# SBUF layout reordered, with a smaller single-row scratch buffer for the sum-of-squares passes

A Trainium2 kernel in raw Bass, reviewed for correctness before it was run.

## The reference

~~~python
import jax, jax.numpy as jnp
from jax import lax
import numpy as np
D_MODEL = 2048
BATCH = 1
SEQ = 256
DEPTH = 1
CHUNK = 64
N_MEM = 256
MIX_WIDTH = D_MODEL
W_A = MIX_WIDTH // 2
G_A = 8
GA_DIM = W_A // G_A
SGU_BLOCK = 128
W_B = MIX_WIDTH - W_A
H_B = 8
DH_B = W_B // H_B
Q_BLOCK = 128
X_HEADS = 4
X_DH = D_MODEL // X_HEADS
D_FF = 5632
EPS = 1e-6
kernel_name = "hybrid_sgu_stickbreak_macaron_block"
def rmsnorm(x, g):
    xf = x.astype(jnp.float32)
    y = xf * lax.rsqrt(jnp.mean(xf * xf, axis=-1, keepdims=True) + EPS)
    return (y * g.astype(jnp.float32)).astype(x.dtype)
def layernorm(x, g, b):
    xf = x.astype(jnp.float32)
    mu = jnp.mean(xf, axis=-1, keepdims=True)
    var = jnp.mean(jnp.square(xf - mu), axis=-1, keepdims=True)
    y = (xf - mu) * lax.rsqrt(var + EPS)
    return (y * g.astype(jnp.float32) + b.astype(jnp.float32)).astype(x.dtype)
def swiglu(x, w_in, w_out):
    gate, up = jnp.split(x @ w_in, 2, axis=-1)
    return (jax.nn.silu(gate) * up) @ w_out
def spatial_gating_unit(za, ln_g, ln_b, w_s, b_s):
    bsz, seq, _ = za.shape
    u, v = jnp.split(za, 2, axis=-1)
    v = layernorm(v.reshape(bsz, seq, G_A, GA_DIM),
                  ln_g.reshape(G_A, GA_DIM), ln_b.reshape(G_A, GA_DIM))
    v = v.reshape(bsz, seq // SGU_BLOCK, SGU_BLOCK, G_A, GA_DIM)
    cidx = jnp.arange(SGU_BLOCK) // CHUNK
    mask = cidx[None, :] <= cidx[:, None]
    w = jnp.where(mask[None], w_s, jnp.zeros((), w_s.dtype))
    mixed = jnp.einsum('gts,bnsgc->bntgc', w, v) + b_s.T[:, :, None]
    return u * mixed.reshape(bsz, seq, W_A)
def stick_breaking_attention(q, k, v):
    seq = q.shape[1]
    q = q * (DH_B ** -0.5)
    outs = []
    for i in range(seq // Q_BLOCK):
        end = (i + 1) * Q_BLOCK
        q_blk = q[:, i * Q_BLOCK:end]
        k_pre, v_pre = k[:, :end], v[:, :end]
        z = jnp.einsum('bqhd,bkhd->bhqk', q_blk, k_pre).astype(jnp.float32)
        t_pos = i * Q_BLOCK + jnp.arange(Q_BLOCK)
        s_pos = jnp.arange(end)
        causal = s_pos[None, :] < t_pos[:, None]
        log_beta = jax.nn.log_sigmoid(z)
        log_1m = jnp.where(causal, jax.nn.log_sigmoid(-z), 0.0)
        rest = lax.cumsum(log_1m, axis=3, reverse=True) - log_1m
        a = jnp.where(causal, jnp.exp(log_beta + rest), 0.0)
        outs.append(jnp.einsum('bhqk,bkhd->bqhd', a.astype(v.dtype), v_pre))
    return jnp.concatenate(outs, axis=1)
def memory_cross_attention(xn, memn, w_cq, w_ckv, w_co):
    bsz, seq, _ = xn.shape
    q = (xn @ w_cq).reshape(bsz, seq, X_HEADS, X_DH) * (X_DH ** -0.5)
    k, v = jnp.split(memn @ w_ckv, 2, axis=-1)
    k = k.reshape(bsz, N_MEM, X_HEADS, X_DH)
    v = v.reshape(bsz, N_MEM, X_HEADS, X_DH)
    s = jnp.einsum('bshd,bmhd->bhsm', q, k).astype(jnp.float32)
    p = jax.nn.softmax(s, axis=-1).astype(v.dtype)
    o = jnp.einsum('bhsm,bmhd->bshd', p, v).reshape(bsz, seq, D_MODEL)
    return o @ w_co
def setup_inputs(seed: int = 0) -> dict:
    key = jax.random.key(seed)
    ks = jax.random.split(key, 32)
    f32 = jnp.float32
    def w(k, shape, fan_in):
        return jax.random.normal(k, shape, f32) * (fan_in ** -0.5)
    def gain(k, shape):
        return 1.0 + 0.05 * jax.random.normal(k, shape, f32)
    L = DEPTH
    return {
        "x": jax.random.normal(ks[0], (BATCH, SEQ, D_MODEL), f32),
        "mem": jax.random.normal(ks[1], (BATCH, N_MEM, D_MODEL), f32),
        "ffn1_norm": gain(ks[2], (L, D_MODEL)),
        "ffn1_w_in": w(ks[3], (L, D_MODEL, 2 * D_FF), D_MODEL),
        "ffn1_w_out": w(ks[4], (L, D_FF, D_MODEL), D_FF),
        "mix_norm": gain(ks[5], (L, D_MODEL)),
        "w_mix_in": w(ks[6], (L, D_MODEL, 2 * W_A + 3 * W_B), D_MODEL),
        "ln_v_gain": gain(ks[7], (L, W_A)),
        "ln_v_bias": 0.02 * jax.random.normal(ks[8], (L, W_A), f32),
        "spatial_w": w(ks[9], (L, G_A, SGU_BLOCK, SGU_BLOCK), SGU_BLOCK),
        "spatial_b": 1.0 + 0.1 * jax.random.normal(ks[10], (L, G_A, SGU_BLOCK), f32),
        "gnorm_a": gain(ks[11], (L, W_A)),
        "gnorm_b": gain(ks[12], (L, W_B)),
        "w_mix_out": w(ks[13], (L, MIX_WIDTH, D_MODEL), MIX_WIDTH),
        "cross_norm": gain(ks[14], (L, D_MODEL)),
        "mem_norm": gain(ks[15], (L, D_MODEL)),
        "w_cq": w(ks[16], (L, D_MODEL, D_MODEL), D_MODEL),
        "w_ckv": w(ks[17], (L, D_MODEL, 2 * D_MODEL), D_MODEL),
        "w_co": w(ks[18], (L, D_MODEL, D_MODEL), D_MODEL),
        "ffn2_norm": gain(ks[19], (L, D_MODEL)),
        "ffn2_w_in": w(ks[20], (L, D_MODEL, 2 * D_FF), D_MODEL),
        "ffn2_w_out": w(ks[21], (L, D_FF, D_MODEL), D_FF),
        "final_norm": gain(ks[22], (D_MODEL,)),
    }
def reference(x, mem, ffn1_norm, ffn1_w_in, ffn1_w_out, mix_norm, w_mix_in,
              ln_v_gain, ln_v_bias, spatial_w, spatial_b, gnorm_a, gnorm_b,
              w_mix_out, cross_norm, mem_norm, w_cq, w_ckv, w_co,
              ffn2_norm, ffn2_w_in, ffn2_w_out, final_norm):
    bsz, seq, _ = x.shape
    h = x
    for l in range(DEPTH):
        h = h + 0.5 * swiglu(rmsnorm(h, ffn1_norm[l]), ffn1_w_in[l], ffn1_w_out[l])
        z = rmsnorm(h, mix_norm[l]) @ w_mix_in[l]
        za = jax.nn.gelu(z[..., :2 * W_A])
        q, k, v = jnp.split(z[..., 2 * W_A:], 3, axis=-1)
        y_a = spatial_gating_unit(za, ln_v_gain[l], ln_v_bias[l], spatial_w[l], spatial_b[l])
        y_b = stick_breaking_attention(q.reshape(bsz, seq, H_B, DH_B),
                                       k.reshape(bsz, seq, H_B, DH_B),
                                       v.reshape(bsz, seq, H_B, DH_B)).reshape(bsz, seq, W_B)
        y = jnp.concatenate([rmsnorm(y_a, gnorm_a[l]), rmsnorm(y_b, gnorm_b[l])], axis=-1)
        h = h + y @ w_mix_out[l]
        h = h + memory_cross_attention(rmsnorm(h, cross_norm[l]), rmsnorm(mem, mem_norm[l]),
                                       w_cq[l], w_ckv[l], w_co[l])
        h = h + 0.5 * swiglu(rmsnorm(h, ffn2_norm[l]), ffn2_w_in[l], ffn2_w_out[l])
    return rmsnorm(h, final_norm)
_drawn_inputs = setup_inputs
def setup_inputs(seed=0):
    import zlib
    import numpy as np
    out = dict(_drawn_inputs(seed))
    spreads = {}
    factors = {'ln_v_gain': 3.582,
     'ln_v_bias': 8.0,
     'cross_norm': 8.0,
     'mem_norm': 8.0,
     'ffn2_norm': 4.025}
    for name, (base, spread) in spreads.items():
        noise = np.random.default_rng([zlib.crc32(name.encode()), seed]).standard_normal(out[name].shape)
        drawn = base * np.exp(spread * noise) if base else spread * noise
        out[name] = __import__('jax').numpy.asarray(drawn.astype(out[name].dtype))
    for name, factor in factors.items():
        out[name] = (out[name] * factor).astype(out[name].dtype)
    return out
~~~

## The kernel before

This version passed the check below.

Parts that the change does not touch are left out, as marked.

~~~python
from contextlib import ExitStack
import concourse.bass as bass
from concourse import mybir
from concourse.alu_op_type import AluOpType as ALU
P = 128
D = 2048
TOK = 256
FF = 5632
W_GROUP = 1024
HEADS_B = 8
EPS = 1e-6
CH = 512
NT = TOK // P
UK = 2
RING = 4
DC = D // CH
KT = D // P
U8 = KT // UK
FKT = FF // P
U22 = FKT // UK
WARM = 8
FJ = FF // CH
FFN1_IN = 0
FFN1_OUT = FFN1_IN + 2 * FJ * U8
MIX_IN = FFN1_OUT + DC * U22
CKV = MIX_IN + 10 * U8
MIX_OUT = CKV + 2 * DC * U8
CQ = MIX_OUT + DC * U8
CO = CQ + DC * U8
FFN2_IN = CO + DC * U8
FFN2_OUT = FFN2_IN + 2 * FJ * U8
UNITS = FFN2_OUT + DC * U22
MIX_COLS = [1024, 1536, 0, 512, 2048, 3072, 2560, 3584, 4096, 4608]
CKV_COLS = [D + CH * c for c in range(DC)] + [CH * c for c in range(DC)]
FILLS = [("x", U8), ("hid1", FJ), ("h1", DC), ("ya0", 1), ("ya1", 1), ("yb0", 1), ("yb1", 1),
         ("h2", DC), ("cq", DC), ("h3", DC), ("hid2", FJ)]
PLAIN_FILLS = ("cq",)
PE_FILLS = [("h1", 1), ("h2", 1), ("cq", DC), ("h3", 1)]
TURNS = [("hid1", FJ), ("h1", DC - 1), ("qk", 4), ("ya0", 1), ("ya1", 1), ("ck0", 1), ("yb0", 1),
         ("ck1", 1), ("yb1", 1), ("ck2", 1), ("ck3", 1), ("h2", DC - 1), ("h3", DC - 1), ("hid2", FJ)]
AUX = ["sgu0", "sgu1"]
# ... lines 42 to 44 left out
STATS = ["x", "h1", "ln0", "ln1", "mem", "ya", "yb", "h2", "h3", "out0", "out1"]
SQUARES = [("x", DC), ("h1", DC), ("mem", DC), ("ya", 2), ("yb", 2), ("h2", DC), ("h3", DC),
           ("out", DC - 1)]
GAIN_ROWS = [("ffn1_norm", 16), ("mix_norm", 16), ("gnorm_a", 8), ("gnorm_b", 8), ("cross_norm", 16),
             ("mem_norm", 16), ("ffn2_norm", 16), ("spatial_b", 8)]
GAIN_AT = {}
for _name, _rows in GAIN_ROWS:
    GAIN_AT[_name] = sum(r for _, r in GAIN_ROWS[:len(GAIN_AT)])
N_GAINS = sum(r for _, r in GAIN_ROWS)
STAGED = [("qk", 4), ("ck", DC), ("cq", DC)]
RESIDUAL = [("x", 1), ("h1", DC), ("h2", DC), ("h3", DC), ("out", DC)]
VALUES = [("bv", 2), ("cv", DC)]
# ... lines 57 to 61 left out
        n += count
    raise KeyError(name)
def split_number(name, k=0):
    return number([f for f in FILLS if f[0] not in PLAIN_FILLS], name, k)
Y_FILLS = ["ya0", "ya1", "yb0", "yb1"]
Y_AT = [(0, 4), (1, 4), (6, 4), (7, 4)]
H3_AT = [(2, 7), (3, 1), (4, 1)]
Y_GAINS = [GAIN_AT["gnorm_a"], GAIN_AT["gnorm_a"] + 4, GAIN_AT["gnorm_b"], GAIN_AT["gnorm_b"] + 4]
CO_PAIR = ([(0, u) for u in range(U8 - 2)] + [(1, u) for u in range(U8 - 2)]
           + [(0, U8 - 2), (0, U8 - 1), (1, U8 - 2), (1, U8 - 1)])
def ring_distance(u, after_long):
    if u >= RING or not after_long:
        return RING
    return U22 % RING if u < U22 % RING else U22 % RING + RING
def slot_loads(base, slot):
    n, at = 0, 0
    while at < base:
        length = U22 if FFN1_OUT <= at < MIX_IN or at >= FFN2_OUT else U8
        n += len(range(slot, length, RING))
        at += length
    return n
def encoder_block(nc, x, x_cols, mem, mem_cols, gain_cols, ws_cols, ffn1_w_in, ffn1_w_out, w_mix_in,
                  ln_v_gain, ln_v_bias, w_mix_out, w_cq, w_ckv, w_co, ffn2_w_in, ffn2_w_out,
                  final_norm, out):
    f32 = mybir.dt.float32
    f32r = mybir.dt.float32r
    ACT = mybir.ActivationFunctionType
    AX = mybir.AxisListType.X
    ctx = ExitStack()
    with ctx:
        def sb(name, shape, dt=f32, scope=ctx):
            return scope.enter_context(nc.sbuf_tensor(name, shape, dt))
        def sem(name):
            return ctx.enter_context(nc.semaphore(name))
        def stat(name):
            return STATS.index(name)
        h = sb("h", [P, NT, D])
        a_hi = sb("a_hi", [P, KT, TOK], f32r)
        a_lo = sb("a_lo", [P, KT, TOK], f32r)
        b_hi = sb("b_hi", [P, KT, TOK], f32r)
        b_lo = sb("b_lo", [P, KT, TOK], f32r)
        raw = sb("raw", [P, RING, UK, CH])
        w_hi = sb("w_hi", [P, RING, UK, CH], f32r)
        w_lo = sb("w_lo", [P, RING, UK, CH], f32r)
        stage = sb("stage", [P, NT, CH])
        memq = sb("memq", [P, NT, CH])
        junk = sb("junk", [P, NT, CH])
        row_gain = sb("row_gain", [P, 2, W_GROUP])
        ident = sb("ident", [P, P])
        tri = sb("tri", [P, P])
        ones = sb("ones", [P, P])
        later = sb("later", [P, P])
        gains = sb("gains", [P, N_GAINS])
        minus_half = sb("minus_half", [P, 8])
        sq = sb("sq", [P, stat("out0"), NT, DC])
        out_sq = sb("out_sq", [P, NT, DC + 1])
        tot = sb("tot", [P, len(STATS), 8])
        rstd = sb("rstd", [P, len(STATS), 8])
        bn = sb("bn", [P, 8, 6])
        mv = sb("mv", [P, 8, 2])
        nmax = sb("nmax", [P, NT])
        esum = sb("esum", [P, NT])
        with ExitStack() as region:
            x_t = sb("x_t", [P, KT, TOK], f32, region)
        with ExitStack() as region:
            mem_t = sb("mem_t", [P, KT, TOK], f32, region)
        with ExitStack() as region:
            hid_hi = sb("hid_hi", [P, FKT - KT, TOK], f32r, region)
            hid_lo = sb("hid_lo", [P, FKT - KT, TOK], f32r, region)
        with ExitStack() as region:
            qk_t = sb("qk_t", [P, 2 * HEADS_B, TOK], f32, region)
            uv = sb("uv", [P, NT, 2 * W_GROUP], f32, region)
            with ExitStack() as inner:
                vb = sb("vb", [P, NT, W_GROUP], f32, inner)
                z = sb("z", [P, 2, 384], f32, inner)
                sp = sb("sp", [P, 2, 384], f32, inner)
                ex = sb("ex", [P, 2, 384], f32, inner)
                ws_t = sb("ws_t", [P, 8, P], f32, inner)
            with ExitStack() as inner:
                cq_t = sb("cq_t", [P, 4, TOK], f32, inner)
                prob = sb("prob", [P, NT, TOK], f32, inner)
                prob_t = sb("prob_t", [P, NT, TOK], f32, inner)
        mem_k = qk_t
        xs = memq[:].rearrange("p t n -> p (t n)").rearrange("p (b n) -> p b n", n=P)
        bounce = nc.dram_tensor("bounce", (sum(n for _, n in TURNS), TOK, CH), f32, kind="Internal").ap()
        mem_v = uv
        final_gain = row_gain[:].rearrange("p a n -> p (a n)").rearrange("p (a n) -> p a n", a=1)
        acc = ctx.enter_context(nc.psum_tensor("acc", [P, 2 * NT, CH], f32))
        tp = ctx.enter_context(nc.psum_tensor("tp", [P, 4, TOK], f32))
        aux = ctx.enter_context(nc.psum_tensor("aux", [P, 2, CH], f32))
        aux4 = aux[:].rearrange("p a (b n) -> p (a b) n", b=2)
        w_loaded = [sem(f"w_loaded{r}") for r in range(RING)]
        w_hi_done = sem("w_hi_done")
        w_lo_done = sem("w_lo_done")
        w_used = sem("w_used")
        t_full = sem("t_full")
        sent = sem("sent")
        fetched = sem("fetched")
        turned = sem("turned")
        t_hi = sem("t_hi")
        t_read = sem("t_read")
        aux_full = sem("aux_full")
        aux_read = sem("aux_read")
        o_hi = sem("o_hi")
        x_in = [sem(f"x_in{q}") for q in range(DC)]
        first_x_in = sem("first_x_in")
        first_w_in = sem("first_w_in")
        first_hi = sem("first_hi")
        first_lo = sem("first_lo")
        x_t_in = [sem(f"x_t_in{u}") for u in range(U8)]
        mem_t_in = [sem(f"mem_t_in{q}") for q in range(DC)]
        mem_hi = sem("mem_hi")
        mem_lo = sem("mem_lo")
        gains_in = sem("gains_in")
        ln_in = sem("ln_in")
        ws_in = sem("ws_in")
        mem_in = sem("mem_in")
        fin_in = sem("fin_in")
        consts = sem("consts")
        silu_done = sem("silu_done")
        hid_done = sem("hid_done")
        staged = sem("staged")
        gelu_done = sem("gelu_done")
        val_done = sem("val_done")
        res_done = sem("res_done")
        sq_done = sem("sq_done")
        stat_in = sem("stat_in")
        stat_out = sem("stat_out")
        v_norm = sem("v_norm")
        v_affine = sem("v_affine")
        ws_done = sem("ws_done")
        ya_done = sem("ya_done")
        qk_done = sem("qk_done")
        z_done = sem("z_done")
        log_done = sem("log_done")
        sp_masked = sem("sp_masked")
        ex_done = sem("ex_done")
        exp_done = sem("exp_done")
        ex_masked = sem("ex_masked")
        yb_done = sem("yb_done")
        cq_done = sem("cq_done")
        nmax_done = sem("nmax_done")
        prob_exp = sem("prob_exp")
        prob_done = sem("prob_done")
        last_ready = sem("last_ready")
        last_done = sem("last_done")
        last_sq = sem("last_sq")
        last_scaled = sem("last_scaled")
        out_act = sem("out_act")
        out_dve = sem("out_dve")
        out_stored = sem("out_stored")
        act_self = sem("act_self")
        dve_self = sem("dve_self")
        pool_self = sem("pool_self")
        block = ctx.enter_context(nc.Block())
        def rate(u, length):
            return len(range(u % RING, length, RING))
        @block.sync
        def _(eng):
            def load(w, index, first, u, after_long=False, wait=True):
                if wait:
                    eng.wait_ge(w_lo_done, first + (u - ring_distance(u, after_long) + 1))
                elif u == 0:
                    eng.dma_start(raw[:, 0, 0], w[0, :, 0:CH]).then_inc(first_w_in, 16)
                    eng.dma_start(raw[:, 0, 1], w[0, :, CH:2 * CH]).then_inc(w_loaded[0], 16)
                    return
                eng.dma_start(raw[:, u % RING].rearrange("p k n -> p (k n)"),
                              w[bass.ds(index, 1)].rearrange("a p n -> p (a n)")
                              ).then_inc(w_loaded[u % RING], 16)
            def send(turn, src, ready, count):
                eng.wait_ge(ready, count)
                eng.dma_start(bounce[bass.ds(turn, 1)].rearrange("a (t p) n -> p (a t) n", p=P), src
                              ).then_inc(sent, 16)
            def fetch(turn, first=False):
# ... lines 236 to 238 left out
                for q in range(4):
                    eng.dma_start(xs[32 * q:32 * q + 32],
                                  bounce[bass.ds(turn, 1), :, q * P:(q + 1) * P].rearrange(
                                      "a (b j) n -> j (a b) n", j=32)).then_inc(fetched, 16)
            def chunk(w, index, base, after_long=False, late=None, early=None, first=False):
# ... lines 244 to 253 left out
            def load_x_t(u):
                eng.dma_start(x_t[:, UK * u:UK * u + UK], x_cols[:, UK * u:UK * u + UK]
                              ).then_inc(x_t_in[u], 16)
            def load_x(q):
# ... lines 258 to 260 left out
            def ffn_in(w, base, hid, late=None):
                for u in range(U8):
                    if late and u == 0:
                        send(*late)
                    if late and u == 2:
                        fetch(late[0])
                    load(w, u, base, u, wait=base != FFN1_IN or u >= RING)
                    if base == FFN1_IN:
                        if u + 1 < U8:
                            load_x_t(u + 1)
                        if u >= RING:
                            load_x(u - RING)
                chunk(w, U8, base + U8)
                with eng.Fori(1, FJ) as j:
                    chunk(w, 2 * U8 * j, base + 2 * U8 * j)
                    chunk(w, 2 * U8 * j + U8, base + 2 * U8 * j + U8, first=base == FFN1_IN,
                          late=(number(TURNS, hid) - 1 + j, stage[:], hid_done, silus[base] + j))
            silus = {FFN1_IN: 0, FFN2_IN: FJ}
            def ffn_out(w, base, hid, in_base, name):
                for u in range(U22):
                    if u == U8:
                        send(number(TURNS, hid, FJ - 1), stage[:], hid_done, silus[in_base] + FJ)
                    if u == U8 + 2:
                        fetch(number(TURNS, hid, FJ - 1))
# ... lines 285 to 295 left out
            for c in range(10):
# ... lines 297 to 299 left out
                if c == 6:
                    eng.wait_ge(sq_done, number(SQUARES, "mem", DC - 1) + 1)
                chunk(w_mix_in, U8 * c, MIX_IN + U8 * c, after_long=c == 0, late=late)
            def keys(k):
# ... lines 304 to 324 left out
            ffn_out(ffn2_w_out, FFN2_OUT, "hid2", FFN2_IN, None)
            def store(t, cols):
                eng.dma_start(out[0, t * P:(t + 1) * P, cols], h[:, t, cols]).then_inc(out_stored, 16)
            for n in range(DC):
                eng.wait_ge(out_act, n + 1)
# ... lines 330 to 335 left out
        def _(eng):
# ... lines 337 to 350 left out
            def rstd_of(name, n):
                k = stat(name)
                eng.wait_ge(stat_in, k + 1)
                eng.tensor_tensor(rstd[:, k, 0:n], tot[:, k, 0:n], minus_half[:, 0:n], ALU.pow
                                  ).then_inc(stat_out, 1)
            def affine(half):
                cols = slice(half * CH, (half + 1) * CH)
                v = uv[:, :, W_GROUP + half * CH:W_GROUP + (half + 1) * CH]
                eng.wait_ge(v_norm, half + 1)
                if half == 0:
                    eng.wait_ge(ln_in, 32)
                for t in range(NT):
                    last = eng.tensor_tensor(v[:, t], v[:, t], row_gain[:, 0, cols], ALU.mult)
                chain(last)
                for t in range(NT):
                    last = eng.tensor_tensor(v[:, t], v[:, t], row_gain[:, 1, cols], ALU.add)
                last.then_inc(v_affine, 1)
            def load_mem(q):
                if q:
                    eng.wait_ge(sq_done, number(SQUARES, "mem", q - 1) + 1)
                eng.dma_start(memq[:], mem[0, :, q * CH:(q + 1) * CH].rearrange("(t p) n -> p t n", p=P)
                              ).then_inc(mem_in, 16)
            rstd_of("x", NT)
            eng.dma_start(row_gain[:, 0], ln_v_gain[0:1, :].broadcast_to([P, W_GROUP])
                          ).then_inc(ln_in, 16)
            eng.dma_start(row_gain[:, 1], ln_v_bias[0:1, :].broadcast_to([P, W_GROUP])
                          ).then_inc(ln_in, 16)
            rstd_of("h1", NT)
# ... lines 379 to 392 left out
            eng.wait_ge(v_affine, 2)
            eng.dma_start(row_gain[:].rearrange("p a n -> p (a n)"),
                          final_norm.rearrange("(a n) -> a n", a=1).broadcast_to([P, D])
                          ).then_inc(fin_in, 16)
# ... lines 397 to 412 left out
        def _(eng):
# ... lines 414 to 416 left out
                ins.then_inc(act_self, 1)
                eng.wait_ge(act_self, steps[0])
            def split(base, n, u, length=U8, after_long=False, wait=True):
                loads = slot_loads(base, u % RING) + u // RING + rate(u, length) * n
                eng.wait_ge(w_loaded[u % RING], 16 * loads + 16)
                if wait:
                    eng.wait_ge(w_used, base + length * n + (u - ring_distance(u, after_long) + 1))
                eng.activation(w_hi[:, u % RING], raw[:, u % RING], ACT.Copy).then_inc(w_hi_done, 1)
            def fill_hi(ready, count, dst, gain=None):
                eng.wait_ge(ready, count)
                if gain is None:
                    eng.activation(dst, tp[:], ACT.Copy).then_inc(t_hi, 1)
                    return
                for i in range(4):
                    last = eng.activation(dst[:, i], tp[:, i], ACT.Copy,
                                          scale=gains[:, bass.ds(gain + i, 1)])
                last.then_inc(t_hi, 1)
            def x_hi(u):
                eng.wait_ge(x_t_in[u], 16)
                for k in range(UK * u, UK * u + UK):
                    last = eng.activation(a_hi[:, k], x_t[:, k], ACT.Copy,
                                          scale=gains[:, GAIN_AT["ffn1_norm"] + k:
                                                      GAIN_AT["ffn1_norm"] + k + 1])
                last.then_inc(t_hi, 1)
            def mem_part_hi(q):
                eng.wait_ge(mem_t_in[q], 16)
                for k in range(4 * q, 4 * q + 4):
                    last = eng.activation(b_hi[:, k], mem_t[:, k], ACT.Copy,
                                          scale=gains[:, GAIN_AT["mem_norm"] + k:
                                                      GAIN_AT["mem_norm"] + k + 1])
                last.then_inc(mem_hi, 1)
            def squares(name, n, src):
                if name != "x" or n > 0:
                    eng.wait_ge(sq_done, number(SQUARES, name) + n)
                for t in range(NT):
                    sums = out_sq[:, t] if name == "out" else sq[:, stat(name), t]
                    last = eng.activation(junk[:, t], src[:, t], ACT.Square,
                                          accum_out=sums[:, bass.ds(n, 1)])
                last.then_inc(sq_done, 1)
            def residual_squares(name, n):
                eng.wait_ge(res_done, number(RESIDUAL, name) + n + 1)
                squares(name, n, h[:, :, bass.ds(CH * n, CH)])
            def to_stage(first, acc_at, rs, free, count):
                eng.wait_ge(w_used, first + U8)
                eng.wait_ge(free, count)
                for t in range(NT):
                    last = eng.activation(stage[:, t], acc[:, NT * acc_at + t], ACT.Copy,
                                          scale=rstd[:, stat(rs), t:t + 1])
                last.then_inc(staged, 1)
            def ffn_in(base, rs, gate_first, hid, first_hi):
                def gate(j):
                    for u in range(U8):
                        split(base, 2 * j, u)
                def up(j, hid_dst=None):
                    for u in range(U8):
                        split(base, 2 * j + 1, u)
                        if u == 1 and hid_dst is not None:
                            fill_hi(turned, number(TURNS, hid) + j, hid_dst)
                        if u < DC - 1 and rs == "x" and isinstance(j, int):
                            for q in ((0, 1), (2,), (3,))[u]:
                                eng.wait_ge(x_in[q], 16)
                                squares("x", q, h[:, :, q * CH:(q + 1) * CH])
                        if u == 3:
                            eng.wait_ge(stat_out, stat(rs) + 1)
                            eng.wait_ge(w_used, base + U8 + 2 * U8 * j)
                            if not isinstance(j, int):
                                eng.wait_ge(sent, 16 * number(TURNS, hid) + 16 * j)
                            for t in range(NT):
                                last = eng.activation(stage[:, t], acc[:, t], ACT.Silu,
                                                      scale=rstd[:, stat(rs), t:t + 1])
                            last.then_inc(silu_done, 1)
                gate_first()
                up(0)
                with eng.Fori(1, DC + 1) as j:
                    gate(j)
                    up(j, first_hi[:, bass.ds(4 * j - 4, 4), :])
                with eng.Fori(DC + 1, FJ) as j:
                    gate(j)
                    up(j, hid_hi[:, bass.ds(4 * j - 4 - KT, 4), :])
            def ffn_out(base, hid, name, h_hi, gain):
                for u in range(U22):
                    split(base, 0, u, U22)
                    if u == U8 + 1:
                        fill_hi(turned, number(TURNS, hid, FJ - 1) + 1, hid_hi[:, FKT - KT - 4:FKT - KT])
                with eng.Fori(1, DC) as n:
                    for u in range(U22):
                        split(base, n, u, U22, after_long=True)
                        if u == 4:
                            eng.wait_ge(res_done, number(RESIDUAL, name) + n)
                            squares(name, n - 1, stage[:])
                        if u == U8 + 1 and h_hi is not None:
                            fill_hi(turned, number(TURNS, name) + n,
                                    h_hi[:, bass.ds(4 * n - 4, 4), :], gain - 4 + 4 * n)
            eng.dma_start(gains[:], gain_cols[:]).then_inc(gains_in, 16)
            eng.dma_start(x_t[:, 0], x_cols[:, 0]).then_inc(first_x_in, 16)
# ... lines 512 to 515 left out
            def first_gate_of_x():
                eng.wait_ge(gains_in, 16)
                for u in range(U8):
                    if u == 0:
                        eng.wait_ge(first_x_in, 16)
                        eng.activation(a_hi[:, 0], x_t[:, 0], ACT.Copy, scale=gains[:, 0:1]).then_inc(first_hi, 1)
                        eng.wait_ge(first_w_in, 16)
                        eng.activation(w_hi[:, 0, 0], raw[:, 0, 0], ACT.Copy).then_inc(first_hi, 1)
                        eng.wait_ge(x_t_in[0], 16)
                        eng.activation(a_hi[:, 1], x_t[:, 1], ACT.Copy, scale=gains[:, 1:2]).then_inc(t_hi, 1)
                        eng.wait_ge(w_loaded[0], 16)
                        eng.activation(w_hi[:, 0, 1], raw[:, 0, 1], ACT.Copy).then_inc(w_hi_done, 1)
                        continue
                    x_hi(u)
                    split(FFN1_IN, 0, u, wait=u >= RING)
            ffn_in(FFN1_IN, "x", first_gate_of_x, "hid1", b_hi)
            ffn_out(FFN1_OUT, "hid1", "h1", a_hi, GAIN_AT["mix_norm"])
            for c in range(10):
                first = MIX_IN + U8 * c
                for u in range(U8):
# ... lines 536 to 541 left out
                    if u == 2 and 1 <= c <= 4:
                        eng.wait_ge(mem_in, 16 * c)
                        squares("mem", c - 1, memq[:])
                    if u == 3 and 1 <= c <= 4:
                        if c == 1:
# ... lines 547 to 564 left out
            for c in range(2 * DC):
                first = CKV + U8 * c
                for u in range(U8):
# ... lines 568 to 571 left out
                    if (c, u) in Y_AT:
                        q = Y_AT.index((c, u))
                        fill_hi(turned, number(TURNS, Y_FILLS[q]) + 1, a_hi[:, 4 * q:4 * q + 4], Y_GAINS[q])
                    if u == 2 and c == 3:
                        eng.wait_ge(yb_done, 2)
# ... lines 577 to 589 left out
            def turned_h2_hi(n):
                fill_hi(turned, number(TURNS, "h2", n) + 1, b_hi[:, 4 * n:4 * n + 4],
                        GAIN_AT["cross_norm"] + 4 * n)
            for c in range(DC):
# ... lines 594 to 601 left out
            def exponentials(head):
                eng.wait_ge(nmax_done, head + 1)
                for t in range(NT):
                    last = eng.activation(prob[:, t], aux4[:, t], ACT.Exp, bias=nmax[:, t:t + 1],
                                          accum_out=esum[:, t:t + 1])
                last.then_inc(prob_exp, 1)
            def head_out_hi(head):
                eng.wait_ge(aux_full, AUX.index(f"o{head}") + 1)
                eng.activation(a_hi[:, 4 * head:4 * head + 4], aux4, ACT.Copy).then_inc(o_hi, 1)
            for c in range(DC):
                for u in range(U8):
# ... lines 613 to 627 left out
                    if u == 6 and c == 0:
                        fill_hi(t_full, number(PE_FILLS, "h2") + 1, b_hi[:, 3 * 4:4 * 4],
                                GAIN_AT["cross_norm"] + 3 * 4)
            def turned_h3_hi(k):
                fill_hi(turned, number(TURNS, "h3", k) + 1, b_hi[:, 4 * k:4 * k + 4],
                        GAIN_AT["ffn2_norm"] + 4 * k)
            for u in range(2 * U8):
                split(CO, 0, u)
                if u == 1:
                    exponentials(2)
                if u == 3:
                    to_stage(CQ + U8 * 3, 1, "h2", t_full, number(PE_FILLS, "cq", 2) + 1)
                if u == 4:
                    head_out_hi(2)
                if u == U8 + 1:
                    exponentials(3)
                if u == U8 + 4:
                    head_out_hi(3)
            for c in range(2, DC):
                for u in range(U8):
                    split(CO, c, u)
                    if u == 3 and c == 2:
                        residual_squares("h3", 0)
                    if u == 4:
                        residual_squares("h3", c - 1)
                    if (c, u) in H3_AT:
                        turned_h3_hi(H3_AT.index((c, u)))
            def first_gate_of_h3():
                for u in range(U8):
                    split(FFN2_IN, 0, u)
                    if (DC, u) in H3_AT:
                        turned_h3_hi(H3_AT.index((DC, u)))
                    if u == 4:
                        residual_squares("h3", DC - 1)
                    if u == 6:
                        fill_hi(t_full, number(PE_FILLS, "h3") + 1, b_hi[:, 12:16], GAIN_AT["ffn2_norm"] + 12)
            ffn_in(FFN2_IN, "h3", first_gate_of_h3, "hid2", a_hi)
            ffn_out(FFN2_OUT, "hid2", "out", None, None)
            def last_square(t, half, cols):
                eng.wait_ge(last_done, (1, 2, 3)[t + half])
                eng.activation(junk[:, t, cols], h[:, t, slice(D - CH + cols.start, D - CH + cols.stop)],
                               ACT.Square, accum_out=out_sq[:, t, DC - 1 + half:DC + half]
                               ).then_inc(last_sq, 1)
            last_square(0, 0, slice(0, CH))
            eng.wait_ge(stat_out, stat("out0") + 1)
            for n in range(DC):
                if n == DC - 1:
                    eng.wait_ge(last_scaled, 1)
                src = stage[:, 0] if n == DC - 1 else h[:, 0, n * CH:(n + 1) * CH]
                eng.activation(h[:, 0, n * CH:(n + 1) * CH], src, ACT.Copy,
                               scale=rstd[:, stat("out0"), 0:1]).then_inc(out_act, 1)
            last_square(1, 0, slice(0, CH // 2))
            last_square(1, 1, slice(CH // 2, CH))
            eng.wait_ge(stat_out, stat("out1") + 1)
            eng.wait_ge(last_scaled, 2)
            chain(eng.activation(h[:, 1, D - CH:D], stage[:, 1], ACT.Copy, scale=rstd[:, stat("out1"), 0:1]))
            eng.dma_start(out[0, P:2 * P, D - CH:D], h[:, 1, D - CH:D]).then_inc(out_stored, 16)
        @block.vector
        def _(eng):
            steps = [0]
            def chain(ins):
                steps[0] += 1
                ins.then_inc(dve_self, 1)
                eng.wait_ge(dve_self, steps[0])
            def split(u, count):
                eng.wait_ge(w_hi_done, count + 1)
                eng.tensor_tensor(w_lo[:, u % RING], raw[:, u % RING], w_hi[:, u % RING].bitcast(f32),
                                  ALU.subtract).then_inc(w_lo_done, 1)
            def fill_lo(split_fill, dst, hi, gain=None):
                eng.wait_ge(t_hi, split_fill + 1)
                if gain is None:
                    eng.tensor_tensor(dst, tp[:], hi.bitcast(f32), ALU.subtract).then_inc(t_read, 1)
                    return
                for i in range(4):
                    last = eng.scalar_tensor_tensor(
                        out=dst[:, i], in0=tp[:, i], scalar=gains[:, bass.ds(gain + i, 1)],
                        in1=hi[:, i].bitcast(f32), op0=ALU.mult, op1=ALU.subtract)
                last.then_inc(t_read, 1)
            def x_lo(u):
                eng.wait_ge(t_hi, split_number("x", u) + 1)
                for k in range(UK * u, UK * u + UK):
                    g = GAIN_AT["ffn1_norm"] + k
                    last = eng.scalar_tensor_tensor(
                        out=a_lo[:, k], in0=x_t[:, k], scalar=gains[:, g:g + 1],
                        in1=a_hi[:, k].bitcast(f32), op0=ALU.mult, op1=ALU.subtract)
                last.then_inc(t_read, 1)
            def mem_part_lo(q):
                eng.wait_ge(mem_hi, q + 1)
                for k in range(4 * q, 4 * q + 4):
                    g = GAIN_AT["mem_norm"] + k
                    last = eng.scalar_tensor_tensor(
                        out=b_lo[:, k], in0=mem_t[:, k], scalar=gains[:, g:g + 1],
                        in1=b_hi[:, k].bitcast(f32), op0=ALU.mult, op1=ALU.subtract)
                last.then_inc(mem_lo, 1)
            def turn(k, dst):
# ... lines 723 to 728 left out
            def residual(done, acc_at, n, scale=1.0):
                eng.wait_ge(w_used, done)
                cols = h[:, :, bass.ds(CH * n, CH)]
                eng.scalar_tensor_tensor(out=cols, in0=acc[:, bass.ds(NT * acc_at, NT), :], scalar=scale,
                                         in1=cols, op0=ALU.mult, op1=ALU.add).then_inc(res_done, 1)
            def mean_square(name, quarters, width):
                eng.wait_ge(sq_done, number(SQUARES, name, quarters - 1) + 1)
                k = stat(name)
                chain(eng.tensor_reduce(out=tot[:, k, 0:NT], in_=sq[:, k, :, 0:quarters], axis=AX,
# ... lines 738 to 746 left out
            def ffn_in(base, rs, gate_first, hid, first_hi, first_lo):
                def hidden(j):
                    eng.wait_ge(silu_done, silus[base] + 1 + j)
                    eng.wait_ge(w_used, base + 2 * U8 + 2 * U8 * j)
                    for t in range(NT):
                        last = eng.scalar_tensor_tensor(
                            out=stage[:, t], in0=acc[:, NT + t], scalar=rstd[:, stat(rs), t:t + 1],
                            in1=stage[:, t], op0=ALU.mult, op1=ALU.mult)
                    last.then_inc(hid_done, 1)
                def gate(j):
# ... lines 757 to 836 left out
            ffn_out(FFN1_OUT, hidden, "hid1", "h1", a_hi, a_lo, GAIN_AT["mix_norm"])
            def normalise_v(half):
                v = uv[:, :, W_GROUP + half * CH:W_GROUP + (half + 1) * CH]
                k = stat(f"ln{half}")
                eng.wait_ge(gelu_done, half + 1)
                for t in range(NT):
                    for g in range(4):
# ... lines 844 to 848 left out
                eng.tensor_scalar(tot[:, k, 0:8], mv[:, :, 1], 1.0, EPS, ALU.mult, ALU.add
                                  ).then_inc(stat_in, 1)
            def apply_v(half):
                v = uv[:, :, W_GROUP + half * CH:W_GROUP + (half + 1) * CH]
                k = stat(f"ln{half}")
# ... lines 854 to 860 left out
                last.then_inc(v_norm, 1)
            def gate_half(half):
                eng.wait_ge(aux_full, AUX.index(f"sgu{half}") + 1)
                eng.wait_ge(gelu_done, 3 + half)
                for g in range(4):
                    u = uv[:, :, (4 * half + g) * P:(4 * half + g + 1) * P]
# ... lines 867 to 1073 left out
            ffn_out(FFN2_OUT, hidden, "hid2", "out", None, None, None)
            def last_residual(t, cols):
                c = h[:, t, slice(D - CH + cols.start, D - CH + cols.stop)]
                eng.scalar_tensor_tensor(out=c, in0=acc[:, NT + t, cols], scalar=0.5, in1=c, op0=ALU.mult,
# ... lines 1078 to 1082 left out
            def last_mean_square(t, parts, squares_done):
                eng.wait_ge(sq_done, number(SQUARES, "out", DC - 2) + 1)
                eng.wait_ge(last_sq, squares_done)
                k = stat(f"out{t}")
                chain(eng.tensor_reduce(out=tot[:, k, 0:1], in_=out_sq[:, t, 0:parts], axis=AX,
# ... lines 1088 to 1105 left out
        def _(eng):
# ... lines 1107 to 1213 left out
            for c in range(10):
# ... lines 1215 to 1223 left out
                for u in range(U8):
# ... lines 1225 to 1227 left out
                    if u == 1 and 4 <= c <= 5:
                        half = c - 4
                        eng.wait_ge(v_affine, half + 1)
                        if half == 0:
                            eng.wait_ge(ws_done, 1)
# ... lines 1233 to 1373 left out
def lay_out(inputs):
# ... lines 1375 to 1385 left out
    def units(name, places):
# ... lines 1387 to 1391 left out
        return np.stack([w[u, :, :, col:col + CH].transpose(1, 0, 2).reshape(P, UK * CH)
                         for col, u in places])
    def chunks(cols, length=U8):
        return [(col, u) for col in cols for u in range(length)]
    in_cols = [side + CH * j for j in range(FJ) for side in (0, FF)]
# ... lines 1397 to 1416 left out
def kernel(**inputs):
# ... lines 1418 to 1423 left out
    for name, a in lay_out(inputs).items():
        arrays["in_" + name] = a
        args.append(nc.dram_tensor("in_" + name, a.shape, mybir.dt.from_np(a.dtype),
                                   kind="ExternalInput").ap())
    out = nc.dram_tensor("out_h", (1, TOK, D), mybir.dt.float32, kind="ExternalOutput").ap()
# ... lines 1429 to 1432 left out
~~~

## The change

The change reorganises SBUF: the small constants and statistics come first, padded by a short gap, and the large tensors follow them. The scratch output of the square activations, `junk`, shrinks from `[P, NT, CH]` to `[P, CH]` and is allocated last. Both token halves now write the same scratch, so a new semaphore `half_squared`, and a wait on `last_sq` in the tail, put those writes in order. The statistics keep their values, and SBUF is saved.

~~~diff
--- before.py
+++ after.py
@@ -94,20 +94,8 @@
         def sem(name):
             return ctx.enter_context(nc.semaphore(name))
         def stat(name):
             return STATS.index(name)
-        h = sb("h", [P, NT, D])
-        a_hi = sb("a_hi", [P, KT, TOK], f32r)
-        a_lo = sb("a_lo", [P, KT, TOK], f32r)
-        b_hi = sb("b_hi", [P, KT, TOK], f32r)
-        b_lo = sb("b_lo", [P, KT, TOK], f32r)
-        raw = sb("raw", [P, RING, UK, CH])
-        w_hi = sb("w_hi", [P, RING, UK, CH], f32r)
-        w_lo = sb("w_lo", [P, RING, UK, CH], f32r)
-        stage = sb("stage", [P, NT, CH])
-        memq = sb("memq", [P, NT, CH])
-        junk = sb("junk", [P, NT, CH])
-        row_gain = sb("row_gain", [P, 2, W_GROUP])
         ident = sb("ident", [P, P])
         tri = sb("tri", [P, P])
         ones = sb("ones", [P, P])
         later = sb("later", [P, P])
@@ -120,8 +108,20 @@
         bn = sb("bn", [P, 8, 6])
         mv = sb("mv", [P, 8, 2])
         nmax = sb("nmax", [P, NT])
         esum = sb("esum", [P, NT])
+        sb("gap", [P, 24])
+        h = sb("h", [P, NT, D])
+        a_hi = sb("a_hi", [P, KT, TOK], f32r)
+        a_lo = sb("a_lo", [P, KT, TOK], f32r)
+        b_hi = sb("b_hi", [P, KT, TOK], f32r)
+        b_lo = sb("b_lo", [P, KT, TOK], f32r)
+        raw = sb("raw", [P, RING, UK, CH])
+        w_hi = sb("w_hi", [P, RING, UK, CH], f32r)
+        w_lo = sb("w_lo", [P, RING, UK, CH], f32r)
+        stage = sb("stage", [P, NT, CH])
+        memq = sb("memq", [P, NT, CH])
+        row_gain = sb("row_gain", [P, 2, W_GROUP])
         with ExitStack() as region:
             x_t = sb("x_t", [P, KT, TOK], f32, region)
         with ExitStack() as region:
             mem_t = sb("mem_t", [P, KT, TOK], f32, region)
@@ -140,8 +140,9 @@
             with ExitStack() as inner:
                 cq_t = sb("cq_t", [P, 4, TOK], f32, inner)
                 prob = sb("prob", [P, NT, TOK], f32, inner)
                 prob_t = sb("prob_t", [P, NT, TOK], f32, inner)
+        junk = sb("junk", [P, CH])
         mem_k = qk_t
         xs = memq[:].rearrange("p t n -> p (t n)").rearrange("p (b n) -> p b n", n=P)
         bounce = nc.dram_tensor("bounce", (sum(n for _, n in TURNS), TOK, CH), f32, kind="Internal").ap()
         mem_v = uv
@@ -184,8 +185,9 @@
         gelu_done = sem("gelu_done")
         val_done = sem("val_done")
         res_done = sem("res_done")
         sq_done = sem("sq_done")
+        half_squared = sem("half_squared")
         stat_in = sem("stat_in")
         stat_out = sem("stat_out")
         v_norm = sem("v_norm")
         v_affine = sem("v_affine")
@@ -449,11 +451,12 @@
                 if name != "x" or n > 0:
                     eng.wait_ge(sq_done, number(SQUARES, name) + n)
                 for t in range(NT):
                     sums = out_sq[:, t] if name == "out" else sq[:, stat(name), t]
-                    last = eng.activation(junk[:, t], src[:, t], ACT.Square,
-                                          accum_out=sums[:, bass.ds(n, 1)])
-                last.then_inc(sq_done, 1)
+                    if t:
+                        eng.wait_ge(half_squared, number(SQUARES, name) + n + 1)
+                    eng.activation(junk[:], src[:, t], ACT.Square, accum_out=sums[:, bass.ds(n, 1)]
+                                   ).then_inc((half_squared, sq_done)[t], 1)
             def residual_squares(name, n):
                 eng.wait_ge(res_done, number(RESIDUAL, name) + n + 1)
                 squares(name, n, h[:, :, bass.ds(CH * n, CH)])
             def to_stage(first, acc_at, rs, free, count):
@@ -664,9 +667,11 @@
             ffn_in(FFN2_IN, "h3", first_gate_of_h3, "hid2", a_hi)
             ffn_out(FFN2_OUT, "hid2", "out", None, None)
             def last_square(t, half, cols):
                 eng.wait_ge(last_done, (1, 2, 3)[t + half])
-                eng.activation(junk[:, t, cols], h[:, t, slice(D - CH + cols.start, D - CH + cols.stop)],
+                if t + half:
+                    eng.wait_ge(last_sq, t + half)
+                eng.activation(junk[:, cols], h[:, t, slice(D - CH + cols.start, D - CH + cols.stop)],
                                ACT.Square, accum_out=out_sq[:, t, DC - 1 + half:DC + half]
                                ).then_inc(last_sq, 1)
             last_square(0, 0, slice(0, CH))
             eng.wait_ge(stat_out, stat("out0") + 1)
~~~

## The check

The check is the build for the chip, then a run in the instruction-level simulator with its race detector on. The run must end, and the outputs must be finite and agree with the reference within bounds. The ways it can end:

A. it passes
B. a data race: two accesses to the same memory (SBUF, PSUM or DRAM) that nothing orders, a PSUM bank conflict among them
C. a semaphore race: a wait that different increments can meet, or an increment or clear that is not ordered with a wait and can change what the wait sees
D. deadlock or hang: instructions wait on each other for ever, whether the build finds the cycle, the simulator stops, or the run times out
E. NaN or inf turns up in an output or on the way
F. wrong values: finite, but they differ from the reference by more than the check allows
G. a read of memory that was never written or still holds another tile's data, or an access out of bounds
H. the build refuses the kernel: no space, an operand or instruction that the hardware rules do not allow, or a check of the builder such as low-precision accumulation
I. the chip stops the program with an error

## The review, before the run

**Semaphore counts.** `squares` runs once per index i = `number(SQUARES, name) + n`. It now increments `half_squared` at t = 0 and `sq_done` at t = 1.
- The t = 1 pass waits for `half_squared` at i + 1, which the t = 0 pass of the same call supplies. Each call first waits for `sq_done` at its own i, as before.
- "x" with n = 0 skips the first wait, and nothing has written `junk` by then.
- In `last_square`, the calls (0,0), (1,0), (1,1) wait for none, 1, 2 on `last_sq`, which matches the increments.
- The step from "out" quarter 2 to `last_square(0, 0)` is ordered through later splits, PE, `w_used` and `last_done`.
- Both semaphores are monotonic. No hang or semaphore race is visible.

**Shapes.** `src[:, t]` is `[P, 512]` and so is `junk[:]`. In the tail, `junk[:, cols]` uses 0:512, 0:256 and 256:512. These are sound.

**Space.** The small tensors and the gap take about 4 KiB. The large ones before the regions take 16 + 64 + 48 + 4 + 4 + 8 = 144 KiB, and the largest region (`hid_hi`, `hid_lo`) takes 56 KiB. That is about 204 KiB of the roughly 208 KiB that the Trainium skill's SBUF page calls usable. The build has room.

**Place of `junk` (least trust).** The regions are overlays: each `with ExitStack() as region:` closes at once, and the next region starts at the same address. Without that reuse the old version would have needed about 300 KiB, so the memory is certainly freed at exit. `junk = sb("junk", [P, CH])` now comes after every region has closed. The first free byte is then the region base, just past `row_gain`.

`junk` takes 2048 bytes per partition, and one k row of `[.., TOK]` f32 is 1024 bytes. So `junk` covers `x_t[:, 0:2]`, `mem_t[:, 0:2]`, `hid_hi[:, 0:2]` and `qk_t[:, 0:2]` (also `mem_k`). The old `junk` was allocated before the regions and aliased none of them. Nothing in the change orders `junk` against these tensors.

By phase:
- **FFN1 in.** The "x" squares run in `up(0)`. Its split waits `w_used` at 8 + 0 - 4 + 1 = 5 units, by which time `x_t[:, 0:2]` has been read. This is harmless.
- **FFN1 out.** `squares(name, n - 1, stage[:])` runs at u = 4 of n = 1..3. `hid_hi[:, 0:2]` holds hidden rows 16 and 17, which PE needs again at u = 8 of each n. PE's previous read precedes the write through `res_done`. PE's next read follows through the later splits. So this is probably ordered, yet PE multiplies by squares: 256 of 5632 hidden features are wrong in three output chunks.
- **Mix.** `mem_t` is filled by DMA over dead `hid_hi` space. `squares("mem", c - 1, memq[:])` waits on `mem_in`, `sq_done` and `half_squared`. None of these is `mem_t_in`, which only `mem_part_hi` waits for. The ACT write to `mem_t[:, 0:2]` can therefore meet the DMA write, or DVE's `in0=mem_t[:, k]` read in `mem_part_lo`. The last "h1" quarter is a second candidate. The exact placement lies in lines left out.
- **Attention and cross attention.** The "ya", "yb" and "h2" squares write over `qk_t`/`mem_k[:, 0:2]`. Other engines fill and read these under `turned` and the like, which were never meant to cover `junk`.
- **FFN2 out.** The corruption of `hid_hi` repeats with the "out" squares.

So the version fails. A race should be reported during the run, before the outputs are compared. If every overlapping pair happens to be ordered, the values are wrong instead. The overwritten data are finite squares, so NaN is unlikely. `gap` is never read.

**Numerics.** The accumulators and gains are unchanged. Only the overlay matters.

Chances: A 6%, B 66%, C 1%, D 1%, E 2%, F 20%, G 2%, H 2%, I 0%.

Forecast: B

## The result

The version read memory that it had not written, or went out of bounds.

~~~text
RuntimeError: Attempt to read data for sbuf tensor hid_hi (id: 34) accessed memory that's potentially conflicting with
  - junk (line 93, 
~~~

## The repair

A later version passed the same check. Against the failing version:

~~~diff
--- before.py
+++ after.py
@@ -115,18 +115,19 @@
         a_lo = sb("a_lo", [P, KT, TOK], f32r)
         b_hi = sb("b_hi", [P, KT, TOK], f32r)
         b_lo = sb("b_lo", [P, KT, TOK], f32r)
         raw = sb("raw", [P, RING, UK, CH])
         w_hi = sb("w_hi", [P, RING, UK, CH], f32r)
         w_lo = sb("w_lo", [P, RING, UK, CH], f32r)
         stage = sb("stage", [P, NT, CH])
         memq = sb("memq", [P, NT, CH])
         row_gain = sb("row_gain", [P, 2, W_GROUP])
+        junk = sb("junk", [P, CH])
         with ExitStack() as region:
             x_t = sb("x_t", [P, KT, TOK], f32, region)
         with ExitStack() as region:
             mem_t = sb("mem_t", [P, KT, TOK], f32, region)
         with ExitStack() as region:
             hid_hi = sb("hid_hi", [P, FKT - KT, TOK], f32r, region)
             hid_lo = sb("hid_lo", [P, FKT - KT, TOK], f32r, region)
         with ExitStack() as region:
             qk_t = sb("qk_t", [P, 2 * HEADS_B, TOK], f32, region)
@@ -135,19 +136,18 @@
                 vb = sb("vb", [P, NT, W_GROUP], f32, inner)
                 z = sb("z", [P, 2, 384], f32, inner)
                 sp = sb("sp", [P, 2, 384], f32, inner)
                 ex = sb("ex", [P, 2, 384], f32, inner)
                 ws_t = sb("ws_t", [P, 8, P], f32, inner)
             with ExitStack() as inner:
                 cq_t = sb("cq_t", [P, 4, TOK], f32, inner)
                 prob = sb("prob", [P, NT, TOK], f32, inner)
                 prob_t = sb("prob_t", [P, NT, TOK], f32, inner)
-        junk = sb("junk", [P, CH])
         mem_k = qk_t
         xs = memq[:].rearrange("p t n -> p (t n)").rearrange("p (b n) -> p b n", n=P)
         bounce = nc.dram_tensor("bounce", (sum(n for _, n in TURNS), TOK, CH), f32, kind="Internal").ap()
         mem_v = uv
         final_gain = row_gain[:].rearrange("p a n -> p (a n)").rearrange("p (a n) -> p a n", a=1)
         acc = ctx.enter_context(nc.psum_tensor("acc", [P, 2 * NT, CH], f32))
         tp = ctx.enter_context(nc.psum_tensor("tp", [P, 4, TOK], f32))
         aux = ctx.enter_context(nc.psum_tensor("aux", [P, 2, CH], f32))
         aux4 = aux[:].rearrange("p a (b n) -> p (a b) n", b=2)
~~~

## Which parts matter

Each of these was run through the same check:

- only the part of the repair at lines 124 to 124 (from `with ExitStack() as region:`) of the failing version: was refused by the build ("ValueError: Tensor name 'junk' already used (TensorDebugInfo(tensor_name='junk', format='NC', shape=VecI64([128, 512]))) /   line 1435, in kernel: encoder_block(nc, *args, out) /   line 145, in encoder_block: junk = sb("junk", [P, CH])")

## Why

**The fault.** The line `junk = sb("junk", [P, CH])` stands after every `with ExitStack() as region:` block has closed. `sb` enters its tensor on the scope it is given, and a region's scope frees its tensors when the block ends. The regions are overlays on one base address. A tensor allocated on `ctx` after they close therefore takes the first free bytes, which begin just past `row_gain`, where `hid_hi` also begins. The error message confirms that `hid_hi` and `junk` overlap.

**Arithmetic.** `junk` is 512 f32, or 2048 bytes per partition. One row of `hid_hi` is 256 values of 4 bytes, or 1024 bytes. So `junk` lies on `hid_hi[:, 0:2]`, which hold hidden rows 16 and 17, because `KT` is 16.

**Order of events, read from the code.**
- The "x" squares write `junk` during `up(0)`. `hid_hi[:, 0:4]` is filled later, at j = 5 of `Fori(DC + 1, FJ)`, where `4 * j - 4 - KT` is 0. That write makes those bytes hidden data.
- In `ffn_out`, chunk 0 runs no squares, so it reads sound rows.
- In chunk n = 1, at `u == 4`, ACT runs `squares(name, n - 1, stage[:])` and writes `junk`, over hidden rows 16 and 17.
- With `UK` of 2, unit u covers rows 2u and 2u + 1, so unit 8 needs exactly those rows.
- ACT issues the split of unit 8 after the squares, so the read that depends on that split comes later.

The write is also held back from the earlier chunk's reads by `eng.wait_ge(res_done, number(RESIDUAL, name) + n)`. Write and read are thus probably ordered, and the complaint is about which tensor owns the bytes: "accessed memory that's potentially conflicting with" `junk`. The "line 93" in the message is the `return` line of `sb`.

**The repair.** It moves the declaration up, directly after `row_gain` and before the first region. `junk` then owns 2 KiB that no region reuses. The tensors ahead of the regions plus the 56 KiB region come to about 204 KiB, so the total becomes about 206 KiB, and the passing run shows that it fits. This cures the aliasing, since the scratch is really disjoint from the overlays.

The two hunks are one move. Adding only the early line was refused with "Tensor name 'junk' already used", so the late line must go as well. That refusal says nothing about addresses.

The repair leaves `half_squared`, the `last_sq` wait, the reordered constants and `gap` as they were, and the version holding them passed. They have no part in the fault.

**Not settled.** The message is cut off. It names neither the reading instruction nor its engine, and the PE code is left out. That the first bad read is the matmul of unit 8 in chunk n = 1 of the first FFN is inferred from the printed code, not reported by the tool. Whether the overlap with `mem_t` or `qk_t` would also have raced later was not run.

## On a chip

Yes, by the code: the squares would overwrite two live rows of `hid_hi`, and 256 of the 5632 hidden features would enter output chunks 1 to 3 of the first FFN with wrong values. The same overlay returns in the second FFN. This rests on the printed code alone; no chip run is shown.

## The review in hindsight

The review named the cause. It saw that `junk` now starts at the region base and covers `hid_hi[:, 0:2]`, and it traced the write at u = 4 against the read at u = 8. It still chose B.

The step "So this is probably ordered, yet PE multiplies by squares" was sound. The wrong step is the conclusion "If every overlapping pair happens to be ordered, the values are wrong instead", which treats an ordered overlap as a matter of wrong values only. For the first failure the review looked to a race in the later phases: "A race should be reported during the run, before the outputs are compared."

It did not ask what the simulator does with an ordered read of `hid_hi` after `junk` has written those bytes. That is a read of another tensor's data, which is case G. It also comes earlier in program order than any of the mix-phase candidates, some of which the review placed in lines left out. Its own FFN1 trace therefore already gave the first failure, yet G received 2%.

"Nothing in the change orders `junk` against these tensors" is true of the change itself, but waits that were already there, `res_done` and the splits, order the FFN1 pair, as the same review found. Its findings on the semaphores, shapes and space agree with the repaired version passing.

## What to carry to other kernels

When a declaration moves past scoped allocations, work out which addresses are free at that line: a long-lived tensor declared after closed scopes can sit on top of their tensors. Count the bytes it covers and find the overlaid rows that are still to be read. If semaphores order the clobbering write before that read, expect the simulator, for most reads, to refuse the read as another tensor's data, and take the first such read in program order before looking for races in later phases.
